# A change to a kernel

A Trainium2 kernel in raw Bass. Each change is traced through the code before it is run; then its result is given, and at the end why.

## The inputs

From the reference program:

~~~python
D_MODEL = 1024
BATCH = 1
SEQ = 512
DEPTH = 2
HEAD_DIM = 64
FOX_HEADS = 8
NSA_HEADS = 8
NSA_KV_HEADS = 2
NSA_GROUP = NSA_HEADS // NSA_KV_HEADS
CMP_BLOCK = 32
CMP_STRIDE = 16
CMP_HIDDEN = 4 * HEAD_DIM
SEL_BLOCK = 64
SEL_TOPK = 16
WINDOW = 512
Q_BLOCK = 128
ROPE_THETA = 500000.0
ROPE_DIM = HEAD_DIM // 4
D_FF = 4 * D_MODEL
RMS_EPS = 1e-6
FORGET_BIAS_INIT = 3.0
FORCE_SCORE = 1e6
NEG_BIG = -1e30
FOX_W = FOX_HEADS * HEAD_DIM
NSA_W = NSA_HEADS * HEAD_DIM
KV_W = NSA_KV_HEADS * HEAD_DIM
SPLITS = (FOX_W, FOX_W, FOX_W, FOX_HEADS, NSA_W, 6 * KV_W, 3 * NSA_HEADS, D_MODEL, D_MODEL)
D_IN = sum(SPLITS)
GRID_W = 64
ROPE_THETA_2 = 10000.0
EPS = 1e-6
PLE_DIM = 256
MLA_HEADS = 8
MLA_Q_LORA = 256
MLA_KV_LORA = 128
MLA_NOPE = 64
MLA_ROPE = 32
MLA_V = 64
GLA_HEADS = 4
GLA_DK = 64
GLA_DV = 128
GLA_GATE_RANK = 16
GLA_GATE_NORM = 16.0
GLA_CHUNK = 64
GQA_HEADS = 16
GQA_KV_HEADS = 4
GQA_HEAD_DIM = 64
N_EXPERTS = 16
EC_CAPACITY_FACTOR = 2
EXPERT_FF = 1024
def setup_inputs(seed=0):
    out = dict(first_inputs(seed))
    for name, value in second_inputs(seed + 1).items():
        if name != "x":
            out[name + "_2"] = value
    return out
def setup_inputs(seed=0):
    import zlib
    import numpy as np
    out = dict(_drawn_inputs(seed))
    spreads = {}
    factors = {'norm_mix': 5.205,
     'b_forget': 3.276,
     'cmp_pos': 8.0,
     'cmp_b1': 8.0,
     'cmp_b2': 6.051,
     'norm_mlp': 3.282,
     'mla_q_norm_2': 8.0,
     'mla_kv_norm_2': 8.0,
     'gla_gate_b_fwd_2': 8.0,
     'gla_gate_w_bwd_2': 3.178,
     'gla_gate_b_bwd_2': 8.0,
     'gla_norm_2': 8.0,
     'gqa_q_norm_2': 8.0,
     'gqa_k_norm_2': 8.0,
     'ple_gate_b_2': 8.0}
    for name, (base, spread) in spreads.items():
        noise = np.random.default_rng([zlib.crc32(name.encode()), seed]).standard_normal(out[name].shape)
        drawn = base * np.exp(spread * noise) if base else spread * noise
        out[name] = __import__('jax').numpy.asarray(drawn.astype(out[name].dtype))
    for name, factor in factors.items():
        out[name] = (out[name] * factor).astype(out[name].dtype)
    return out
~~~

## The kernel

This version passes the check below. Parts that the changes do not touch are left out, as marked.

~~~python
from contextlib import ExitStack, contextmanager
import itertools
import numpy as np
import concourse.bass as bass
from concourse import mybir
F32 = mybir.dt.float32
F32R = mybir.dt.float32r
U32 = mybir.dt.uint32
ALU = mybir.AluOpType
ACT = mybir.ActivationFunctionType
AX = mybir.AxisListType
P = 128
T = 512
TT = T // P
D = 1024
# ... lines 16 to 23 left out
HD = 64
# ... lines 25 to 67 left out
SEMS = Names(banks=[], now=0, used=[])
MOST_NAMES = 48
@contextmanager
def stage(nc, label, names, clear=()):
    bank = SEMS.banks[SEMS.now]
    SEMS["now"] ^= 1
    sems = dict(zip(names.split(), bank, strict=False))
# ... lines 75 to 84 left out
        self.hi, self.lo = hi, lo
# ... lines 86 to 91 left out
    empty.hi, empty.lo = made.hi, made.lo
# ... lines 93 to 107 left out
def out(rows, cols, mm, a=None, v=None, behind=0, run=None, bank=None, first=True, final=True, needs=None):
    return Names(rows=rows, cols=cols, mm=mm, a=a, v=v, behind=behind, run=run, bank=bank, first=first, final=final, needs=needs)
def tile(kc, n, load, outs, fence=False, raw=False):
    return Names(kc=kc, n=n, load=load, outs=outs, fence=fence, raw=raw)
def flips(C, src, dst, n=DC, halves=False):
    return Names(C=C, src=src, dst=dst, n=n, rms=None, halves=halves)
# ... lines 114 to 116 left out
    rows = norm_rows_of(ring)
    return Names(C=C, src=lambda i, j: rows[:, i, j * P:(j + 1) * P], dst=h, n=DC,
                 halves=False, rms=Names(gain=gain))
# ... lines 120 to 122 left out
def gemm(nc, label, ps, ring, tiles, pre=0, nxt=(), lead=None, also=(), side=None, banks=NB, idle=None):
# ... lines 124 to 127 left out
    with ExitStack() as ctx:
# ... lines 129 to 141 left out
        last = [sum(len(os) for os in outs_of[:n + 1]) for n in range(len(tiles))]
# ... lines 143 to 157 left out
        bank = [k % banks if o.bank is None else o.bank for k, o in enumerate(outs)]
        before = [max((j for j in range(k) if bank[j] == bank[k] and (outs[j].a or outs[j].v)), default=None) for k in range(len(outs))]
        names = "out_done hi_done split evac_a evac_v chain_a chain_v also flipped lead_hi lead_done"
        with stage(nc, label, f"{names} {side.names}" if side else names, clear=ready) as (block, s):
            s.update(done_a=done_a, done_v=done_v)
            @block.sync
            def _(sp):
                if side:
                    side.sp(sp, s)
                for n, t in enumerate(tiles[:n_w]):
# ... lines 168 to 173 left out
                    if n >= RING:
                        sp.wait_ge(s.split, splits(n - RING))
                        if tiles[n - RING].raw:
                            sp.wait_ge(s.out_done, last[n - RING])
# ... lines 178 to 192 left out
            def _(pe):
# ... lines 194 to 234 left out
                if idle is not None:
                    rounded = idle()
                    pe.wait_ge(s.evac_v, done_v[max(j for j in range(len(outs)) if bank[j] == 0)])
# ... lines 238 to 240 left out
            def _(act):
                chain = Chain(act, s.chain_a)
                def split(n):
# ... lines 244 to 257 left out
                    if last_in_home(n) is not None:
                        act.wait_ge(s.out_done, last[last_in_home(n)])
# ... lines 260 to 268 left out
                for n in range(len(tiles)):
                    for m in ahead_of(n):
                        split(m)
                    for k in range(last[n] - len(outs_of[n]), last[n]):
# ... lines 273 to 275 left out
                        if o.a:
                            act.wait_ge(s.out_done, k + 1)
                            o.a(act, ps[0:o.rows, bank[k], 0:o.cols], Names(chain=chain, s=s, k=k, done_a=done_a, done_v=done_v)).then_inc(s.evac_a, 1)
# ... lines 279 to 281 left out
            def _(dve):
# ... lines 283 to 312 left out
                for n in range(len(tiles)):
                    for m in ahead_of(n):
                        split(m)
                    for k in range(last[n] - len(outs_of[n]), last[n]):
# ... lines 317 to 319 left out
                        if o.v:
# ... lines 321 to 324 left out
                            o.v(dve, ps[0:o.rows, bank[k], 0:o.cols], Names(chain=chain, s=s, k=k, done_a=done_a, done_v=done_v)).then_inc(s.evac_v, 1)
# ... lines 326 to 332 left out
    return out(rows, T, [m for j, k in enumerate(ks) for m in products(w[:, j, c0:c0 + rows], acts[:, k, :])], **evac)
def tm(w, acts, i, c0, cols, ks, **evac):
    return out(P, cols, [m for j, k in enumerate(ks) for m in products(acts[:, k, i * P:(i + 1) * P], w[:, j, c0:c0 + cols])], **evac)
# ... lines 336 to 379 left out
def attention(nc, label, ps, C, groups, kind, oT, ring, nxt, cmp=None, scratch=None):
# ... lines 381 to 398 left out
    with ExitStack() as ctx:
# ... lines 400 to 413 left out
        with stage(nc, label, names) as (block, s):
# ... lines 415 to 427 left out
            def _(pe):
# ... lines 429 to 491 left out
                def cmp_flip():
                    pe.wait_ge(s.c_normed, 1)
                    for a in range(2):
                        for i in range(TT):
                            mm = pe.transpose(ps[:, 6 + a, i * P:(i + 1) * P], pc[:, a, i, :, :].rearrange("p r n -> p (r n)"), C.ident[:, :])
# ... lines 497 to 512 left out
            def _(act):
                def exponentials(u):
# ... lines 515 to 521 left out
                    for a in range(2):
                        act.activation(probs[:, u % (LAG + 1), a, 0:n], ps[:, S_BANK + 2 * (u % 2) + a, 0:n], ACT.Exp,
                                       bias=top[:, u % 8, a:a + 1], accum_out=total[:, u % 8, a:a + 1],
# ... lines 525 to 630 left out
def log_sigmoid(act, dve_ready, act_chain, z, t):
    act_chain.link(act.activation(t, z, ACT.Abs))
    act_chain.link(act.activation(t, t, ACT.Exp, scale=-1.0))
    act.activation(t, t, ACT.Ln, bias=1.0).then_inc(dve_ready, 1)
def first_tiles(w_in):
    return [tile(DC, 256, lambda slot, n=n: [(slot, W(w_in, DC, COL_QB + 256 * n, 256))], None) for n in range(2)]
def block1_layer(nc, ps, ring, C, x, I, l, pre, nxt):
    with ExitStack() as ctx:
# ... lines 639 to 644 left out
        with ExitStack() as c2:
# ... lines 646 to 692 left out
            with ExitStack() as c3:
# ... lines 694 to 697 left out
                for c in range(4):
                    groups.append(Names(chunk=c, qk=lambda a, c=c: (qa[rows(a), c, :], ka[rows(a), c, :]),
                                        v=lambda a, kb, c=c: va[:, kb, 128 * c + 64 * a:128 * c + 64 * a + 64],
                                        bias=lambda a, n, c=c: (sel[rows(a), 2 * c + a, :], negc[rows(a), 0:n]), gate=None, cmp=None, sharp=None))
                for c in range(4):
                    for b, kk in ((1, ksd), (2, kwd)):
                        groups.append(Names(chunk=4 + c, qk=lambda a, c=c, kk=kk: (qb[rows(a), c, :], kk[rows(a), c // 2, :]),
                                            v=lambda a, kb, c=c, b=b: vsw[:, kb, (b - 1) * 128 + c // 2 * 64:(b - 1) * 128 + c // 2 * 64 + 64],
                                            bias=None, gate=lambda a, i, c=c, b=b: g[:, i, 6 * c + 3 * a + b:6 * c + 3 * a + b + 1],
# ... lines 707 to 710 left out
        with ExitStack() as c2:
# ... lines 712 to 714 left out
            w_out = residual_tiles(I["w_out"][l], mixed, DC, added(x), needs=lambda q: 8 * q + 7)
# ... lines 716 to 726 left out
def feed_forward(nc, ctx, ps, ring, C, x, w_up, w_down, gain, nxt):
# ... lines 728 to 735 left out
    SUMS, MEAN, STD, RSTD = range(4)
# ... lines 737 to 740 left out
    st, rows = C.norm_st, norm_rows_of(ring)
    SUM_A, SUM_B, BIAS, ROOT = range(4)
    names = "out_done hi_done split taken squared a_hi a_lo combined copied first_added added t1 t2 t3 t4 flipped lead_hi lead_done ones m_squared m_mean m_root m_inverse diag spread kept n_squared n_bias n_std n_rstd n_scaled"
# ... lines 744 to 769 left out
    with stage(nc, "mlp", names, clear=ready) as (block, s):
        @block.sync
        def _(sp):
            for m in range(QUARTERS):
                if m:
                    last = m - 1
                    for n, (t, slot) in enumerate(zip(up_of(w_up, m), slots(m))):
                        if n == 0:
                            sp.wait_ge(s.split, splits(last, X2))
                            sp.wait_ge(s.t4, last + 1)
                        elif n == 1:
                            sp.wait_ge(s.split, splits(last, Y2))
                            sp.wait_ge(s.t2, last + 1)
                            sp.wait_ge(s.t3, last + 1)
                        elif n == 2:
                            sp.wait_ge(s.split, splits(last, X3))
                        else:
                            sp.wait_ge(s.split, splits(last, X4))
# ... lines 788 to 801 left out
        def _(pe):
# ... lines 803 to 839 left out
            for j in range(DC):
                for i in range(TT):
                    mm = pe.transpose(ps[:, j, i * P:(i + 1) * P], x[:, i, j * P:(j + 1) * P], C.ident[:, :])
# ... lines 843 to 857 left out
        def _(act):
# ... lines 859 to 875 left out
            def square(m, j):
                act.wait_ge(s.taken, took(m, j // 2, j % 2))
                act.activation(u[:, j, :], u[:, j, :], ACT.Square).then_inc(s.squared, 1)
# ... lines 879 to 888 left out
            def copy(m):
                for i in range(2):
                    act.wait_ge(s.out_done, outs(m, X1, i))
                    if m:
                        act.wait_ge(s.added, 6 * m)
# ... lines 894 to 903 left out
            for i in range(TT):
                act.activation(u[:, 2 * i:2 * i + 2, :].rearrange("p a n -> p (a n)"), x[:, i, :], ACT.Square, accum_out=small[:, SUMS, i:i + 1]).then_inc(s.m_squared, 1)
# ... lines 906 to 949 left out
            for i in range(2):
                act.wait_ge(s.taken, took(m, Y2, i))
                act.activation(u[:, 2 * i:2 * i + 2, :].rearrange("p a n -> p (a n)"), x[:, i, :], ACT.Square, accum_out=st[:, SUM_A, i:i + 1]).then_inc(s.n_squared, 1)
                act.wait_ge(s.n_squared, i + 1)
                act.activation(st[:, ROOT, i:i + 1], st[:, SUM_A, i:i + 1], ACT.Sqrt, scale=1.0 / D, bias=C.eps[:, :]).then_inc(s.n_std, 1)
            for i in (2, 3):
                act.wait_ge(s.added, 6 * m + 1 + i)
                act.activation(u[:, 2 * i, :], x[:, i, 512:1024], ACT.Square, accum_out=st[:, SUM_A, i:i + 1]).then_inc(s.n_squared, 1)
            for i in (2, 3):
                act.wait_ge(s.taken, took(m, X4, i - 2))
                act.activation(u[:, 2 * i + 1, :], x[:, i, 0:512], ACT.Square, accum_out=st[:, SUM_B, i:i + 1]).then_inc(s.n_squared, 1)
                act.wait_ge(s.n_squared, i + 3)
                act.wait_ge(s.n_bias, 1)
                act.activation(st[:, ROOT, i:i + 1], st[:, SUM_B, i:i + 1], ACT.Sqrt, scale=1.0 / D, bias=st[:, BIAS, i:i + 1]).then_inc(s.n_std, 1)
        @block.vector
        def _(dve):
# ... lines 966 to 981 left out
            def first_mix(m, half):
                k1, k2 = slice(2 * half, 2 * half + 2), slice(4 + 2 * half, 6 + 2 * half)
                dve.wait_ge(s.a_lo, 14 * m + (10 if half else 6))
                dve.tensor_tensor(u[:, k2, 256:512], u[:, k1, 256:512], u[:, k2, 256:512], ALU.subtract).then_inc(s.combined, 1)
            def other_mixes(m, half):
                k1, k2 = slice(2 * half, 2 * half + 2), slice(4 + 2 * half, 6 + 2 * half)
                n = 8 * m + 4 * half
# ... lines 989 to 1002 left out
            def sum_up(m, n):
                for i in range(2):
# ... lines 1005 to 1007 left out
                    else:
                        dve.wait_ge(s.added, 6 * m + i + 1)
# ... lines 1010 to 1029 left out
            def pass_on(m, n, i0, c, sign):
                for i in range(2):
                    d = x[:, i0 + i, 512 * c:512 * c + 512]
                    dve.wait_ge(s.taken, took(m, n, i))
                    dve.tensor_tensor(d, d, v[:, i, :], sign).then_inc(s.added, 1)
# ... lines 1035 to 1055 left out
            for i in range(TT):
                dve.tensor_scalar(diag[:, i, :], C.ident[:, :], small[:, RSTD, i:i + 1], None, ALU.mult).then_inc(s.diag, 1)
            lo(0, 3)
            dve.wait_ge(s.kept, 1)
            for m in range(QUARTERS):
# ... lines 1061 to 1112 left out
                dve.wait_ge(s.added, 6 * m + 2)
# ... lines 1114 to 1124 left out
                dve.wait_ge(s.added, 6 * m + 6)
# ... lines 1126 to 1149 left out
def residual_tiles(w, actT, chunks, add, row0=0, needs=None, pairwise=False):
    held, quarters = [], chunks // 4
    def piece(w, c, i, q, **more):
        return out(P, 512, [m for j in range(4) for m in products(actT[:, 4 * q + j, i * P:(i + 1) * P], w[:, j, :])],
                   bank=4 * c + i, first=(q == 0), needs=needs(q) if needs and c == 0 and i == 0 else None, **more)
    def pieces(w, c, q):
        if pairwise and c == 1:
# ... lines 1157 to 1159 left out
            rest = [out(P, 512, [m for k in range(8) for m in products(actT[:, k, i * P:(i + 1) * P], held[k // 4][:, k % 4, :])],
                        bank=4 * c + i, **add(i, c)) for i in (2, 3)]
# ... lines 1162 to 1165 left out
def added(x, alpha=None):
# ... lines 1167 to 1174 left out
def opening(nc, C, x, ring, I, columns, gains, nxt):
    rows, st = norm_rows_of(ring), C.norm_st
    with ExitStack() as ctx:
        later = ctx.enter_context(sbuf(nc, "later_f32", [P, 2 * P + HD], F32))
        cmp = ctx.enter_context(sbuf(nc, "cmp_f32", [P, TT, 32], F32))
        with stage(nc, "n0", "x_in0 x_in1 x_in2 x_in3 columns_in tables_in squared std rstd scaled copied") as (block, s):
            x_in = [s.x_in0, s.x_in1, s.x_in2, s.x_in3]
            tables = [(C.ident[:, :], I["c_ident"]), (later[:, :], I["c_later"]), (cmp[:, :, :], I["c_cmp_neg"]), (C.heads, I["c_heads"]),
# ... lines 1183 to 1195 left out
            def _(act):
                act.wait_ge(s.columns_in, 16)
                act.activation(st[:, 2, 0:1], C.eps[:, :], ACT.Sqrt)
                for i in range(TT):
                    act.wait_ge(x_in[i], 16)
                    act.activation(rows[:, i, :], x[:, i, :], ACT.Square, accum_out=st[:, 0, i:i + 1]).then_inc(s.squared, 1)
                    act.wait_ge(s.squared, i + 1)
                    act.activation(st[:, 1, i:i + 1], st[:, 0, i:i + 1], ACT.Sqrt, scale=1.0 / D, bias=C.eps[:, :]).then_inc(s.std, 1)
                act.wait_ge(s.tables_in, 16 * len(tables))
                for dst, src in ((C.ident_r[:, :], C.ident[:, :]), (C.later[:, :], later[:, :]), (C.marks[:, :], C.heads), (C.cmp_neg[:, :, :], cmp[:, :, :])):
# ... lines 1206 to 1222 left out
def layer_norm_beside(nc, ctx, C, x, gain_dram, bias_dram, label):
    FRONT, BACK = 4, 10
    rows = ctx.enter_context(sbuf(nc, f"{label}_rows", [P, 2, D], F32))
# ... lines 1226 to 1248 left out
    def row(i, both=True):
# ... lines 1250 to 1253 left out
    def deviation(i):
        def go(act, s):
            act.wait_ge(s.l_moments, i + 1)
            act.activation(st[:, i, 2:3], st[:, i, 1:2], ACT.Sqrt, bias=C.eps[:, :]).then_inc(s.l_std, 1)
# ... lines 1258 to 1267 left out
    rows = [(t.fb, I["b_forget"][l].rearrange("(h a) -> h a", a=1))]
# ... lines 1269 to 1296 left out
def prepare_beside(ps, C, I, fg, g, kvc, negc, rotated, sga, sgb, tail, small, small_loads):
# ... lines 1298 to 1357 left out
    def flip_gates(pe, s):
        pe.wait_ge(s.evac_a, s.done_a[OUT_NARROW])
        for t in range(TT):
            mm = pe.transpose(ps[:, FLIP_BANK, t * 32:(t + 1) * 32], fg[:, t * P:(t + 1) * P], C.ident[0:32, 0:32])
# ... lines 1362 to 1367 left out
    def flip_hidden(pe, s):
        pe.wait_ge(s.evac_a, s.done_a[OUT_CMP_END])
        pe.wait_ge(s.gates_done, 1)
        for n in range(2):
            mm = pe.transpose(ps[:, FLIP_BANK, n * P:(n + 1) * P], h_tm[:, n * P:(n + 1) * P], C.ident[:, :])
# ... lines 1373 to 1389 left out
    def forget(act, s):
# ... lines 1391 to 1393 left out
        c.link(act.activation(fz, fg[0:H1, :], ACT.Identity, bias=fb))
# ... lines 1395 to 1400 left out
    def keep_keys(act, s):
        act.wait_ge(s.k_done, 1)
        act.wait_ge(s.zeroed, 5)
        act.activation(kcmp[:, :, 0:N_CMP], ps[:, K_BANK, 0:2 * N_CMP].rearrange("p (g n) -> p g n", g=2), ACT.Identity, bias=b2k).then_inc(s.k_kept, 1)
    def forget_done(act, s):
        act.wait_ge(s.f_done, 1)
    def make_blocks(dve, s):
# ... lines 1408 to 1410 left out
        for a in range(2):
            for n in range(2):
                v = kvc[:, 2 * a + n, :].rearrange("p (m t two) -> p t m two", t=8, two=2)
                for half in range(2):
                    ins = dve.tensor_tensor(blk[:, a, 8 * half:8 * half + 8, n * N_CMP:(n + 1) * N_CMP], v[:, :, half:half + N_CMP, 0],
                                            pos[:, a, 8 * half:8 * half + 8].unsqueeze(2).broadcast_to([P, 8, N_CMP]), ALU.add)
# ... lines 1417 to 1448 left out
    side.update(kcmp=kcmp, vcmp=vcmp, h_tm=h_tm, blk=blk, b1=b1)
    return side
def sums_norm(nc, label, ps, C, jobs, add, back, ring=None, nxt=()):
    n_jobs, m = len(jobs), back.shape[0]
    with ExitStack() as ctx:
# ... lines 1454 to 1456 left out
        with stage(nc, label, "squared ones_ready summed std inverse split spread scaled") as (block, s):
# ... lines 1458 to 1462 left out
            def _(act):
                for n, (x, _) in enumerate(jobs):
                    if n >= 4:
                        act.wait_ge(s.summed, n - 3)
                    act.activation(sq[:, n % 4, :], x, ACT.Square).then_inc(s.squared, 1)
                act.activation(back_r[:, :, :], back, ACT.Copy).then_inc(s.ones_ready, 1)
                act.wait_ge(s.summed, n_jobs)
                act.activation(r[:, 0, :], ps[0:m, 0, :], ACT.Sqrt, bias=C.eps[0:m, :]).then_inc(s.std, 1)
# ... lines 1471 to 1482 left out
            def _(pe):
                for n in range(n_jobs):
                    pe.wait_ge(s.squared, n + 1)
                    pe.matmul(ps[0:m, 0, :], add[:, n, :], sq[:, n % 4, :], start=(n == 0), stop=(n == n_jobs - 1)).then_inc(s.summed, 1)
# ... lines 1487 to 1493 left out
def even_beside(nc, ctx, ps, C, I, x, ring, n_split, cq, ckv, cs, gq, gk, lr, og, small, gains, add, back):
# ... lines 1495 to 1529 left out
    def square_queries(act, s):
# ... lines 1531 to 1533 left out
        act.activation(squares[0], chunks[0], ACT.Square).then_inc(s.e_squared, 1)
        act.wait_ge(s.evac_v, s.done_v[1])
        act.activation(squares[1], chunks[1], ACT.Square).then_inc(s.e_squared, 1)
    def square_keys(act, s):
        act.wait_ge(s.evac_a, s.done_a[2])
        act.activation(squares[2], chunks[2], ACT.Square).then_inc(s.e_squared, 1)
    def gate(act, s, c, d):
        act.wait_ge(s.e_z, at(c, d) + 1)
        act.activation(la[:, at(c, d), :], ps[:, SUM_BANK + (at(c, d) + 1) % 4, :], ACT.Identity, bias=gb[:, d, c:c + 1]).then_inc(s.e_gate, 1)
# ... lines 1543 to 1553 left out
    def roots_and_gates(act, s):
        act.wait_ge(s.e_summed, 3)
        act.activation(roots[:, 0, :], ps[0:2, SUM_BANK, :], ACT.Sqrt, bias=C.eps[0:2, :]).then_inc(s.e_std, 1)
        for n in range(3):
            gate(act, s, n // 2, n % 2)
    def sigmoids(act, s):
# ... lines 1560 to 1565 left out
        for n in range(4):
            act.activation(spare[:, n, :], spare[:, n, :], ACT.Ln, bias=1.0).then_inc(s.e_log, 1)
# ... lines 1568 to 1648 left out
    def flip(*ns):
        def go(pe, s):
            for n in ns:
                pe.wait_ge(s.e_mixed, n + 1)
                for i in range(TT):
                    mm = pe.transpose(ps[:, FLIP_BANK + n, i * P:(i + 1) * P], spare[:, n, i * P:(i + 1) * P], C.ident[:, :])
# ... lines 1655 to 1685 left out
    side.update(qg=qg, kg=kg, kut=cum[:, :, :].rearrange("p (c d) t -> p c d t", c=2), dec=dec)
    return side
def gla(nc, ps, ring, C, I, G, v, r, og, nxt):
    nch = T // GC
    with ExitStack() as ctx:
# ... lines 1691 to 1702 left out
        with stage(nc, "gs", "mask_in norm_in zeroed grown updated scored masked mixed out_done squares reduced std inverse weighted silu") as (block, s):
# ... lines 1704 to 1757 left out
            def _(act):
                act.activation(r[:, :, :], r[:, :, :], ACT.Silu).then_inc(s.silu, 1)
                act.activation(sm[:, 3, 0, 0:1], C.eps[:, :], ACT.Sqrt)
                for i in range(TT):
                    act.wait_ge(s.out_done, i + 1)
                    act.activation(sg[:, i, :], ps[:, O_BANK_G + i, :], ACT.Square).then_inc(s.squares, 1)
                    act.wait_ge(s.reduced, i + 1)
                    act.activation(sm[:, 1, i, :], sm[:, 0, i, :], ACT.Sqrt, scale=1.0 / 128, bias=C.eps[:, :]).then_inc(s.std, 1)
            @block.vector
            def _(dve):
# ... lines 1768 to 1777 left out
                for m, (step, d) in enumerate(updates):
# ... lines 1779 to 1782 left out
                    for c in range(2):
                        for a in range(2):
                            rows, cols = slice(64 * a, 64 * a + 64), slice(128 * a, 128 * a + 128)
                            last = dve.scalar_tensor_tensor(st[rows, d, c, to, cols], st[rows, d, c, n, cols],
                                                            dec[rows, c, d, n:n + 1], ps[rows, m % 2, 256 * c + 128 * a:256 * c + 128 * a + 128], ALU.mult, ALU.add)
                    last.then_inc(s.updated, 1)
                    if m in behind:
                        keep(behind.index(m))
                dve.wait_ge(s.silu, 1)
# ... lines 1792 to 1887 left out
def even_mixer(nc, outer, ps, ring, C, I, x, mixT, og, nxt):
    w_in, w_uq, w_ukv = I["w_in_even_2"][0], I["w_uq_2"][0], I["w_ukv_2"][0]
    E = EVEN
    with ExitStack() as ctx:
# ... lines 1892 to 1931 left out
        groups = [Names(chunk=c, qk=lambda a, c=c: (qh[:, 2 * c + a, :], kh[:, 2 * c + a, :]),
                        v=lambda a, kb, c=c: vm[:, kb, HD * (2 * c + a):HD * (2 * c + a) + HD], bias=None, gate=None, cmp=None, sharp=None) for c in range(4)]
# ... lines 1934 to 1937 left out
def odd_mixer(nc, ps, ring, C, I, x, mixT, nxt):
    w_in = I["w_in_odd_2"][0]
    with ExitStack() as ctx:
# ... lines 1941 to 1965 left out
        groups = [Names(chunk=c, qk=lambda a, c=c: (q[rows(a), c, :], k[rows(a), c // 2, :]),
                        v=lambda a, kb, c=c: v[:, kb, HD * (c // 2):HD * (c // 2) + HD], bias=None, gate=None, cmp=None,
# ... lines 1968 to 1970 left out
def heads_beside(nc, ctx, ps, C, I, q, k, rq):
# ... lines 1972 to 1975 left out
    before = [sum(x.shape[1] for x, _ in turning[:n]) for n in range(len(turning) + 1)]
# ... lines 1977 to 1987 left out
    q_sums = [ps[:, bank, 64:128].rearrange("p (i h) -> p i h", i=TT) for bank in (SUM_BANK, FLIP_BANK)]
    def query(c):
        def a(e, p, st):
# ... lines 1991 to 1994 left out
            return e.activation(sq[:, c % 4, :], p, ACT.Square)
# ... lines 1996 to 2016 left out
    def square_keys(act, s):
# ... lines 2018 to 2021 left out
        for m in range(4):
            act.activation(sq[:, m, :], k[:, m, :], ACT.Square).then_inc(s.n_squared, 1)
# ... lines 2024 to 2048 left out
    def root_keys(act, s):
        act.wait_ge(s.n_summed, 1)
        act.activation(rk[:, :, :], k_sums, ACT.Sqrt, scale=1.0 / HD, bias=C.eps[:, :]).then_inc(s.n_std, 1)
    def root_queries(g):
        def go(act, s):
            act.wait_ge(s.n_summed, g + 2)
            act.activation(rq[:, :, 4 * g:4 * g + 4], q_sums[g % 2][:, :, 4 * g:4 * g + 4], ACT.Sqrt, bias=ones[:, 2:3]).then_inc(s.n_std, 1)
# ... lines 2056 to 2064 left out
    def flip_keys(pe, s):
        pe.wait_ge(s.n_inverse, 1)
        for i in range(TT):
            mm = pe.transpose(ps[0:8, FLIP_BANK, i * P:(i + 1) * P], rk[:, i, :], C.ident[:, :])
# ... lines 2069 to 2121 left out
    side.update(query=query)
    return side
ROUTE_A, ROUTE_B = 6, 7
def route_beside(nc, ctx, ps, C, x, xT, pt, pT, pb, I, iota, pos, aff_s, E, i):
# ... lines 2126 to 2160 left out
    def logits_by_token(pe, s):
        pe.wait_ge(s.taken, 1)
        for t in range(TT):
            mm = pe.transpose(ps[:, ROUTE_B, t * NE:(t + 1) * NE], affT[:, t * P:(t + 1) * P], C.ident[0:NE, 0:NE])
        mm.then_inc(s.logits, 1)
    def affinities_by_expert(pe, s):
        pe.wait_ge(s.aff_done, 1)
        for t in range(TT):
            mm = pe.transpose(ps[0:NE, ROUTE_A, t * P:(t + 1) * P], aff[:, t, :], C.ident[:, :])
        mm.then_inc(s.aff_flipped, 1)
    def places_by_token(pe, s):
        pe.wait_ge(s.placed, 1)
        for t in range(TT):
            mm = pe.transpose(ps[:, ROUTE_B, t * NE:(t + 1) * NE], work[:, 1, t * P:(t + 1) * P], C.ident[0:NE, 0:NE])
        mm.then_inc(s.back, 1)
    def p_by_feature(pe, s):
        pe.wait_ge(s.pt_in, 16)
        pe.wait_ge(s.pos_done, 1)
        for j in range(2):
            for t in range(TT):
                mm = pe.transpose(ps[:, ROUTE_A + j, t * P:(t + 1) * P], pt[:, t, j * P:(j + 1) * P], C.ident[:, :])
# ... lines 2182 to 2281 left out
def gather(pe, ps, bank, x, E, j):
    for t in range(TT):
        mm = pe.matmul(ps[:, bank + j // 4, j % 4 * P:j % 4 * P + P], x[:, t, pairs_of(j)], E.sel_now[:, t, :], start=(t == 0), stop=(t == TT - 1))
    return mm
def take_rows(act, ps, bank, E, b):
    return act.activation(E.xe[:, :, 4 * b:4 * b + 4, :], ps[:, bank + b, :].rearrange("p (j a c) -> p a j c", j=4, a=2), ACT.Copy)
def experts(nc, ps, ring, C, w1, w3, w2, acc, x, iota, pos, aff_s, E, i, gain, bias, store=None, nxt=()):
    order = (w1, w3, w2)
    quarters = D // 256
# ... lines 2291 to 2297 stand in the diff
            return ctx.enter_context(sbuf(nc, f"{name}{i}", shape, dt))
        gate, hid, hidT = sb("gate", [P, 2, 512]), sb("hid", [P, 2, 512]), sb("hidT", [P, DC, P])
        selT_now, g_now = sb("selT_now", [P, T], F32R), sb("g_now", [P, 1])
        xe, sel_now, pos_now, aff_now = (E[n] for n in ("xe", "sel_now", "pos_now", "aff_now"))
        ye = pair(nc, ctx, f"ye{i}", [P, D])
        rows, y, st = sb("ln2_rows", [P, 2, D]), sb("ln2_y", [P, TT, D]), sb("ln2_st", [P, 6, TT])
        junk = sb("ln2_junk", [P, TT, D])
        SUM, LESS_MEAN, SQUARES, STD, RSTD, UNREAD = range(6)
        def col(row, t):
            return st[:, row, t:t + 1]
        ready = ring.sets[ring.now] + E.ready
        ring.now ^= 1
        slots = RING + AHEAD
        def slot(n):
# ... lines 2312 to 2317 stand in the diff
                turn(it)
            turn(turns - 1)
        def first(it):
            return isinstance(it, int) and it == 0
        def last(it):
            return isinstance(it, int) and it == turns - 1
        names = "tiles_done y_half pos_staged aff_staged selected sel_flipped selT_done weighed g_done gathered xe_done silu hid_done flipped hidT_done ye_hi ye_done scattered added n_rows n_sum n_mean n_squares n_std n_rstd n_less n_done stored"
        with stage(nc, f"ex{i}", names, clear=ready) as (block, s):
            def tiles_done(it, n):
                return it * per + n + 1
            @block.sync
            def _(sp):
# ... lines 2330 to 2338 left out
                with sp.Fori(0, turns - 1) as it:
                    turn(it, per)
                turn(turns - 1, per - slots)
                for n, dram in enumerate((gain, bias)):
                    sp.dma_start(rows[:, n, :], dram.rearrange("(a n) -> a n", a=1).broadcast_to([P, D])).then_inc(s.n_rows, 16)
                for j, t in enumerate(nxt[:RING]):
                    sp.wait_ge(s.tiles_done, tiles_done(turns - 1, per - slots + j))
# ... lines 2346 to 2353 left out
            def _(pool):
# ... lines 2355 to 2358 left out
                def turn(it):
                    if not last(it):
# ... lines 2361 to 2367 left out
            def _(pe):
# ... lines 2369 to 2371 left out
                        if j == DC - 1:
                            mm.then_inc(s.gathered, 1)
                def flip_selection(it):
                    if not first(it):
                        pe.wait_ge(s.added, it * SC)
                    for t in range(TT):
                        mm = pe.transpose(ps[:, TR_BANK, t * P:(t + 1) * P], sel_now[:, t, :], C.ident[:, :])
                    mm.then_inc(s.sel_flipped, 1)
                    if not first(it):
                        pe.wait_ge(s.aff_staged, it)
# ... lines 2382 to 2391 stand in the diff
                    for m in range(pairs):
                        q = m % quarters
                        if m == 0 and not first(it):
                            pe.wait_ge(s.xe_done, it * 2)
                        if m == W2_PAIR:
                            if not last(it):
# ... lines 2398 to 2403 stand in the diff
                            for half in range(2):
                                for j in range(4):
                                    mm = pe.transpose(ps[:, TR_BANK + half, j * P:(j + 1) * P], hid[:, half, pairs_of(j)], C.ident[:, :])
# ... lines 2407 to 2412 stand in the diff
                            pe.wait_ge(ready[n % slots], it * (16 * per // slots) + 16 * (n // slots + 1))
                        bank = (H1_BANK, H3_BANK, Y_BANK)[m // quarters]
                        by_half = [(kk, half) for half in range(2) for kk in range(2)]
                        for kk, half in by_half if m == pairs - 1 else sorted(by_half):
                            k = 2 * q + kk
                            for a in range(2):
                                rows = slice(a * CAP, (a + 1) * CAP)
                                lhsT = xe[:, a, k, :] if m < W2_PAIR else hidT[:, k, rows]
                                mm = pe.matmul(ps[rows, bank + half, :], lhsT, slot(2 * m + a)[:, kk, 512 * half:512 * half + 512],
                                               start=(k == 0), stop=(k == DC - 1))
                                if kk == 1 and half == 1:
# ... lines 2424 to 2426 left out
                        if m < quarters and not first(it):
                            if m == 0:
                                pe.wait_ge(s.ye_done, it * 2)
                                pe.wait_ge(s.selT_done, it)
                            for n in (2 * m, 2 * m + 1):
                                if n >= 2:
                                    pe.wait_ge(s.added, it * SC - SC + n - 1)
                                scatter(n)
                        if m == quarters:
                            flip_selection(it)
                in_turns(pe, turn)
                pe.wait_ge(s.selT_done, turns)
                pe.wait_ge(s.hid_done, turns)
# ... lines 2440 to 2446 stand in the diff
                    act.wait_ge(s.gathered, it)
                    for b in range(2):
                        take_rows(act, ps, H1_BANK, E, b).then_inc(s.xe_done, 1)
                def turn(it):
                    act.wait_ge(s.tiles_done, tiles_done(it, 2 * quarters - 1))
                    if not first(it):
                        act.wait_ge(s.hid_done, it)
                    act.activation(gate[:, :, :], ps[:, H1_BANK:H1_BANK + 2, :], ACT.Silu).then_inc(s.silu, 1)
                    act.wait_ge(s.sel_flipped, it + 1)
                    act.activation(selT_now[:, :], ps[:, TR_BANK, :], ACT.Copy).then_inc(s.selT_done, 1)
                    act.wait_ge(s.flipped, it + 1)
                    act.activation(hidT[:, :, :], ps[:, TR_BANK:TR_BANK + 2, :].rearrange("p b (j c) -> p (b j) c", j=4), ACT.Copy).then_inc(s.hidT_done, 1)
                    if not last(it):
                        take(it + 1)
                    act.wait_ge(s.g_done, it + 1)
                    for half in range(2):
                        if half:
                            act.wait_ge(s.tiles_done, tiles_done(it, per - 1))
                        else:
                            act.wait_ge(s.y_half, it * 2 + 2)
                        act.activation(ye.hi[:, 512 * half:512 * half + 512], ps[:, Y_BANK + half, :], ACT.Copy, scale=g_now[:, :]).then_inc(s.ye_hi, 1)
# ... lines 2468 to 2481 stand in the diff
            def _(dve):
                def select_next(it):
                    dve.wait_ge(s.pos_staged, it)
                    select(dve, E, iota).then_inc(s.selected, 1)
                def add(count, n, bank=None):
                    dve.wait_ge(s.scattered, count)
                    d = acc[:, n // 2, 512 * (n % 2):512 * (n % 2) + 512]
                    dve.tensor_tensor(d, d, ps[:, TR_BANK + n % 2 if bank is None else bank, :], ALU.add).then_inc(s.added, 1)
                def turn(it):
                    if not first(it):
                        for n in range(SC):
                            add(it * SC - SC + n + 1, n)
# ... lines 2494 to 2498 left out
                    if not last(it):
                        select_next(it + 1)
                    dve.wait_ge(s.silu, it + 1)
# ... lines 2502 to 2505 left out
                    for half in range(2):
                        cols = slice(512 * half, 512 * half + 512)
                        dve.wait_ge(s.ye_hi, it * 2 + half + 1)
                        dve.scalar_tensor_tensor(ye.lo[:, cols], ps[:, Y_BANK + half, :], g_now[:, :],
                                                 ye.hi[:, cols].bitcast(F32), ALU.mult, ALU.subtract).then_inc(s.ye_done, 1)
                in_turns(dve, turn)
                def last_add(half, t):
                    n = 2 * t + half
                    dve.wait_ge(s.added, (turns - 2) * SC + n + 1)
                    add((turns - 1) * SC + TT * half + t + 1, n, LAST_BANKS[half][t])
                def mean(t):
                    dve.wait_ge(s.n_sum, t + 1)
# ... lines 2518 to 2540 stand in the diff
        cols = slice(512 * n, 512 * n + 512)
        mm = [m for j in range(4) for m in products(xT[0][:, 4 * q + j, t * P:(t + 1) * P], w[:, j, :])]
        bank = (4 * n + t) % ROUTE_A
        if q == 0:
            return out(P, 512, mm, bank=bank, final=False)
        mm.append((C.marks[:, n:n + 1].broadcast_to([P, P]), pb[0][:, :]))
        return out(P, 512, mm, bank=bank, first=False, **to(acc[0][:, t, cols], "A", 1.0, ACT.Sigmoid))
    def embed(w, hf, t):
        cols = slice(512 * hf, 512 * hf + 512)
        def v(e, p, st):
            g = acc[0][:, t, cols]
# ... lines 2552 to 2554 left out
        return out(P, 512, [m for k in range(2) for m in products(pT[0][:, k, t * P:(t + 1) * P], w[:, k, cols])], v=v)
# ... lines 2556 to 2559 left out
def block2_layer(nc, ps, ring, C, x, I, i, store, nxt):
    late = {n: [] for n in ("xT", "pT", "pb", "acc")}
    ple = ple_tiles(I, i, late["xT"], late["pT"], late["pb"], C, x, late["acc"])
    with ExitStack() as ctx:
        mixT = Pair(None, None)
        w_o = residual_tiles(I["w_o_2"][i], mixT, DC, added(x, ALPHA), pairwise=True)
# ... lines 2566 to 2575 left out
    with ExitStack() as ctx:
        def sb(name, shape, c=ctx):
            return c.enter_context(sbuf(nc, f"{name}{i}", shape, F32))
        acc = sb("acc", [P, TT, D])
# ... lines 2580 to 2585 left out
        with ExitStack() as c2:
            xT, pT = pair(nc, c2, f"xT{i}", [P, DC, T]), pair(nc, c2, f"pT{i}", [P, 2, T])
            pb = c2.enter_context(sbuf(nc, f"pb{i}", [P, 512], F32R))
            for n, tensor in (("xT", xT), ("pT", pT), ("acc", acc), ("pb", pb)):
# ... lines 2590 to 2593 left out
        experts(nc, ps, ring, C, I["w1_2"][i], I["w3_2"][i], I["w2_2"][i], acc, x, iota, pos, aff_s, E, i, I["ln2_g_2"][i], I["ln2_b_2"][i], store, nxt)
def build(nc, I, result, sizes=None):
    with ExitStack() as ctx:
        def sb(name, shape):
            return ctx.enter_context(sbuf(nc, name, shape, F32))
        SEMS.update(banks=[[ctx.enter_context(nc.semaphore(f"stage{a}_{n}")) for n in range(MOST_NAMES)] for a in range(2)], now=0, used=[])
        ps = ctx.enter_context(nc.psum_tensor("ps", [P, NB, BANK], F32))
# ... lines 2601 to 2604 left out
        C = Names(gains=[gains[:, DC * n:DC * n + DC] for n in range(2 * DEPTH + 1)], ident=sb("ident", [P, P]), ones=sb("ones", [P, HD]), cmp_row=columns[:, 0:1], eps=columns[:, 1:2], rstd=columns[:, 4:8],
# ... lines 2606 to 2621 left out
def swap(n, starts, half):
    m = np.zeros((n, n), np.float32)
    for a in starts:
        for j in range(half):
            m[a + half + j, a + j] = -1.0
            m[a + j, a + half + j] = 1.0
    return m
def constants():
    q = np.arange(P)
    c = {"c_ident": np.eye(P), "c_ones": np.ones((P, P)), "c_heads": q[:, None] % LO == np.arange(H1)[None, :]}
    r, row, last = q[:, None] % HD, q[None, :], q[:, None] % HD == HD - 1
    first, second = (row == r) & ~last, np.where(last, row < HD, row == HD + r)
    c["c_later"] = np.concatenate([first, second, np.where(last | (row[:, 0:HD] > r), NEG, 0.0)], 1)
# ... lines 2635 to 2644 left out
    for n, rot, rows, starts, size in ((2, 32, list(range(16)) * 8, (0, 32, 64, 96), P), (3, 64, list(range(32)) * 4, (0, 64), P)):
        ax = rot // 2
        base = np.float32(10000.0) ** (-np.arange(0, ax, 2, dtype=np.float32) / np.float32(ax))
        row, col = np.arange(T) // 64, np.arange(T) % 64
        cr, sr = rope_tables(row, base, list(range(len(base))) + [len(base)])
        cc, sc = rope_tables(col, base, list(range(len(base))))
# ... lines 2651 to 2657 left out
        add = np.zeros((P, len(row_of), m), np.float32)
# ... lines 2659 to 2681 left out
~~~

## The check

Each version is built for the chip and then run in the instruction-level simulator with its race detector on. The run must end, and the outputs must be finite and agree with the reference within bounds. A version can fail by a data race, a semaphore race, a deadlock, NaN or inf, wrong values, a read of memory that it has not written, or a refusal by the build. The simulator fills memory that was never written with NaN and refuses most reads of bytes that still belong to an earlier tile.

## Change 1, to the kernel above

~~~diff
--- before.py
+++ after.py
@@ -2291,7 +2291,8 @@
     pairs, turns, W2_PAIR = quarters * len(order), NE // 2, 2 * quarters
     per = 2 * pairs
     H1_BANK, H3_BANK, TR_BANK, Y_BANK = 0, 2, 4, 6
-    LAST_BANKS = ((4, 5, 0, 1), (2, 3, 6, 7))
+    LAST_BANKS = ((0, 2, 4, 6), (1, 3, 5, 7))
+    ON_PE = 2
     SC = 2 * TT
     with ExitStack() as ctx:
         def sb(name, shape, dt=F32):
@@ -2312,6 +2313,10 @@
             n = n % slots
             home, first = (ring.slots, 0) if n < RING else (E.front, RING)
             return home[:, n - first, :].rearrange("p (k n) -> p k n", k=2)
+        def summed(t):
+            if t < ON_PE:
+                return ps[:, LAST_BANKS[0][t]:LAST_BANKS[0][t] + 2, :].rearrange("p b c -> p (b c)")
+            return acc[:, t, :]
         def in_turns(eng, turn):
             turn(0)
             with eng.Fori(1, turns - 1) as it:
@@ -2382,10 +2387,14 @@
                     for t in range(TT):
                         mm = pe.matmul(ps[:, TR_BANK + 1, 0:2], sel_now[:, t, :], aff_now[:, t, :], start=(t == 0), stop=(t == TT - 1))
                     mm.then_inc(s.weighed, 1)
-                def scatter(n, bank=None):
+                def sums_so_far(t):
+                    pe.wait_ge(s.added, (turns - 1) * SC)
+                    for half in range(2):
+                        pe.matmul(ps[:, LAST_BANKS[half][t], :], C.ident[:, :], acc[:, t, 512 * half:512 * half + 512], start=True, stop=False)
+                def scatter(n, bank=None, onto=False):
                     t, half = n // 2, n % 2
                     bank = TR_BANK + n % 2 if bank is None else bank
-                    pe.matmul(ps[:, bank, :], selT_now[:, t * P:(t + 1) * P], ye.hi[:, 512 * half:512 * half + 512], start=True, stop=False)
+                    pe.matmul(ps[:, bank, :], selT_now[:, t * P:(t + 1) * P], ye.hi[:, 512 * half:512 * half + 512], start=not onto, stop=False)
                     pe.matmul(ps[:, bank, :], selT_now[:, t * P:(t + 1) * P], ye.lo[:, 512 * half:512 * half + 512],
                               start=False, stop=True).then_inc(s.scattered, 1)
                 def turn(it):
@@ -2398,6 +2407,9 @@
                                 pe.wait_ge(s.selected, it + 1)
                                 pe.wait_ge(s.silu, it + 1)
                                 gather_next(range(DC // 2))
+                            if last(it):
+                                pe.wait_ge(s.silu, it + 1)
+                                sums_so_far(0)
                             pe.wait_ge(s.hid_done, it + 1)
                             pe.wait_ge(s.selT_done, it + 1)
                             pe.wait_ge(s.g_done, it + 1)
@@ -2407,6 +2419,8 @@
                             mm.then_inc(s.flipped, 1)
                             if not last(it):
                                 gather_next(range(DC // 2, DC))
+                            else:
+                                sums_so_far(1)
                             pe.wait_ge(s.hidT_done, it + 1)
                         for a in range(2):
                             n = 2 * m + a
@@ -2440,7 +2454,7 @@
                 for half in range(2):
                     pe.wait_ge(s.ye_done, turns * 2 - 1 + half)
                     for t in range(TT):
-                        scatter(2 * t + half, LAST_BANKS[half][t])
+                        scatter(2 * t + half, LAST_BANKS[half][t], onto=t < ON_PE)
             @block.scalar
             def _(act):
                 def take(it):
@@ -2468,14 +2482,17 @@
                 in_turns(act, turn)
                 act.activation(col(UNREAD, 0), C.eps[:, :], ACT.Sqrt)
                 def total(t):
-                    act.wait_ge(s.added, (turns - 1) * SC + TT + t + 1)
-                    act.activation(junk[:, t, :], acc[:, t, :], ACT.Copy, accum_out=col(SUM, t)).then_inc(s.n_sum, 1)
+                    if t < ON_PE:
+                        act.wait_ge(s.scattered, (turns - 1) * SC + TT + t + 1)
+                    else:
+                        act.wait_ge(s.added, (turns - 1) * SC + TT - 2 * ON_PE + t + 1)
+                    act.activation(junk[:, t, :], summed(t), ACT.Copy, accum_out=col(SUM, t)).then_inc(s.n_sum, 1)
                 total(0)
                 for t in range(TT):
                     if t + 1 < TT:
                         total(t + 1)
                     act.wait_ge(s.n_mean, t + 1)
-                    act.activation(junk[:, t, :], acc[:, t, :], ACT.Square, bias=col(LESS_MEAN, t), accum_out=col(SQUARES, t)).then_inc(s.n_squares, 1)
+                    act.activation(junk[:, t, :], summed(t), ACT.Square, bias=col(LESS_MEAN, t), accum_out=col(SQUARES, t)).then_inc(s.n_squares, 1)
                     act.wait_ge(s.n_squares, t + 1)
                     act.activation(col(STD, t), col(SQUARES, t), ACT.Sqrt, scale=1.0 / D, bias=C.eps[:, :]).then_inc(s.n_std, 1)
             @block.vector
@@ -2518,23 +2535,21 @@
                     dve.tensor_scalar(col(LESS_MEAN, t), col(SUM, t), -1.0 / D, None, ALU.mult).then_inc(s.n_mean, 1)
                     dve.wait_ge(s.n_mean, t + 1)
                 def centre(t):
-                    dve.scalar_tensor_tensor(y[:, t, :], acc[:, t, :], col(LESS_MEAN, t), rows[:, 0, :], ALU.add, ALU.mult).then_inc(s.n_less, 1)
+                    dve.scalar_tensor_tensor(y[:, t, :], summed(t), col(LESS_MEAN, t), rows[:, 0, :], ALU.add, ALU.mult).then_inc(s.n_less, 1)
                 def finish(t):
                     dve.wait_ge(s.n_std, t + 1)
                     dve.reciprocal(col(RSTD, t), col(STD, t)).then_inc(s.n_rstd, 1)
                     dve.wait_ge(s.n_rstd, t + 1)
                     dve.wait_ge(s.n_less, t + 1)
                     dve.scalar_tensor_tensor(x[:, t, :], y[:, t, :], col(RSTD, t), rows[:, 1, :], ALU.mult, ALU.add).then_inc(s.n_done, 1)
-                for t in range(TT):
+                for t in range(ON_PE, TT):
                     last_add(0, t)
-                last_add(1, 0)
-                last_add(1, 1)
                 dve.wait_ge(s.n_rows, 32)
                 for t in range(TT):
                     mean(t)
                     centre(t)
-                    if t + 2 < TT:
-                        last_add(1, t + 2)
+                    if t + ON_PE < TT:
+                        last_add(1, t + ON_PE)
                     finish(t)
 def ple_tiles(I, i, xT, pT, pb, C, x, acc):
     def gate(w, n, q, t):
~~~

### Trace

**Step 1. Hunks.**
- H1: `LAST_BANKS` becomes `((0, 2, 4, 6), (1, 3, 5, 7))`; `ON_PE = 2`.
- H2: `summed(t)` gives PSUM banks 0-1 (t=0), 2-3 (t=1), else `acc[:, t, :]`.
- H3: `sums_so_far(t)` waits on `added`, then runs two identity matmuls of `acc` into PSUM; `scatter` gets `start=not onto`.
- H4: last turn, `m == W2_PAIR`: waits on `silu`, then `sums_so_far(0)`, banks 0, 1.
- H5: last turn, after `flipped`: `sums_so_far(1)`, banks 2, 3.
- H6: final scatters go to the new banks, with `onto` for t<2.
- H7: ScalarE `total` has new waits on `scattered` and `added`; Copy and Square read `summed(t)`.
- H8: VectorE `centre` reads `summed(t)`; `last_add` remains only for t = 2, 3.

**Step 2. Numbers.** TT=4, SC=8, quarters=4, W2_PAIR=8, pairs=12. With 16 experts turns=8, so the last `it` is 7 and `(turns - 1) * SC` = 56.

**Step 3. Can `pe.wait_ge(s.added, 56)` be met?** PE issues scatters in turns 1..7 at m=0..3, eight per turn, so 56 in all, before m=8 of turn 7. VectorE adds at the head of its turn 7 with `add(it * SC - SC + n + 1, n)`, counts 49..56, each needing only `scattered`. `added` reaches 56 without anything PE does after m=3, and the same wait orders the read of `acc` behind its last writers.

**Step 4. Are banks 0-1 free for `sums_so_far(0)`?** ScalarE's Silu reads `ps[:, H1_BANK:H1_BANK + 2, :]` and increments `silu`; PE waits for `silu` ≥ 8. `take(7)` read these banks in turn 6, and PE waited for `xe_done` ≥ 14 at m=0. Both ScalarE readers are done. VectorE's lines 2502 to 2505, which increment `hid_done`, are left out; their PSUM operands cannot be read here.

**Step 5. Banks 2-3 for `sums_so_far(1)`.** It follows `pe.wait_ge(s.hid_done, it + 1)`, which covers the step that forms `hid` from the H3 result. The W2 matmuls write only banks 6-7 and the transposes banks 4-5, so no `start=True` lands on banks 0-3 between seed and final scatter. Each seed writes all 128 partitions × 512 columns with `start=True`, and the `onto` scatters accumulate on set bits.

**Step 6. Legality of the new matmul.** `C.ident` is F32 from `sb("ident", [P, P])`, `acc` is F32, the output is one bank of 512 fp32 columns. Both operands are SBUF and share a dtype. The group mixes an F32 matmul with F32R ones and stays open across other groups in other banks; the Trainium skill does not say that either is refused. This stays a small build risk.

**Step 7. Final scatters.** Half 0: t=0..3 go to banks 0, 2, 4, 6, `scattered` 57..60. Half 1: banks 1, 3, 5, 7, `scattered` 61..64. Half 0 waits for `ye_done` ≥ 15, half 1 for ≥ 16.
- Bank 6 was read by ScalarE (`ye.hi`, half 0) and then by VectorE after `ye_hi`; `ye_done` 15 follows both. Bank 7 is covered likewise by 16.
- Banks 4-5 were read for `hidT` (PE waited on `hidT_done`), for `selT_now` (`selT_done` ≥ 8) and for the weights (`g_done`).
- While half 0 writes banks 0, 2, 4, 6, the engines may still read bank 7, a different bank.

**Step 8. The new `added` counts.** VectorE order: `last_add(0, 2)` gives 57, `last_add(0, 3)` 58, `last_add(1, 2)` 59 (loop trip t=0), `last_add(1, 3)` 60 (trip t=1). `total(2)` waits for 56+4−4+2+1 = 59 and `total(3)` for 60, which match. `total(0)` waits for `scattered` ≥ 61 (bank 1 written, bank 0 at 57) and `total(1)` for 62. The `add` counts are 59, 60, 63, 64 on banks 4, 6, 5, 7, matching step 7. The inner waits `(turns - 2) * SC + n + 1` are at most 56 and already met.

**Step 9. Deadlock in the norm tail?** ScalarE runs total(0), total(1), waits `n_mean` 1, Square(0), Sqrt(0), total(2) on `added` 59. VectorE runs mean(0), centre(0), `last_add(1, 2)` (59), finish(0) on `n_std` 1, mean(1), centre(1), `last_add(1, 3)` (60), finish(1). ScalarE's total(3) comes after Sqrt(1) and needs 60, which VectorE posts before finish(1). Every wait is fed by an earlier instruction on the other side; no cycle forms.

**Step 10. Do two engines meet on banks 0-1?** ScalarE's Copy in total(0) ends before VectorE starts, through `n_sum` ≥ 1 in `mean(0)`. Then:
- ScalarE: `act.wait_ge(s.n_mean, t + 1)`, then Square reads `summed(0)`.
- VectorE: `dve.wait_ge(s.n_mean, t + 1)`, then `centre(0)` reads `summed(0)`.

Both are released by the same value, `n_mean` = 1. `centre` does not wait on `n_squares`, and the Square does not wait on `n_less`; `n_std` is awaited only in `finish`, after `centre`. In the passing code both read `acc` in SBUF, where two readers are harmless. Now both read banks 0-1 on all 128 partitions. The Trainium skill, page "PSUM — Partial Sum Buffer", states that two engines on one bank and quadrant at once raise a collision error, and that this includes a ScalarE read against a VectorE read. ScalarE may be held a little by total(1), but no semaphore orders the pair. The suspicion stands: an unordered PSUM bank conflict.

**Step 11. The same at t=1.** Square(1) and `centre(1)` both start on `n_mean` = 2 and both read banks 2-3. total(1), the earlier reader, is ordered by `n_sum` ≥ 2. For t=2, 3 the operands are SBUF again and the pair does no harm.

**Step 12. Remaining operands.** `summed(t)` spans two adjacent banks, 1024 fp32 contiguous per partition, within ScalarE's 4K PSUM free size. `centre` has one PSUM tensor input, one SBUF tensor and an SBUF pointer scalar, inside VectorE's limit of one PSUM tensor input. `acc[:, 0:2, :]` misses the last contribution, but the printed readers of those rows now use `summed`.

**Step 13. Removed blocks.** `last_add(0, 0)`, `(0, 1)`, `(1, 0)`, `(1, 1)` carried waits on `scattered` and `added`. VectorE's view of banks 0-1 now runs through `scattered` 61 → total(0) → `n_sum` 1 → mean(0) → `n_mean`, a complete chain against PE's writes. It does nothing for the pair in step 10.

**Step 14. Forecast.** Counts, values and waits against PE hold. The fault that remains is the unordered ScalarE/VectorE read of banks 0-1, then 2-3, missing its ordering on every schedule. It is read against read, so it depends on the detector counting such a pair as a bank conflict; the hardware rule does. A build refusal of the mixed group would come earlier but has no stated rule behind it. The expected result is a data race at `centre(0)` against Square(0).

Verdict before the run: it fails with a data race (chance of passing: 27 in 100).

### Result

The version failed with a data race.

~~~text
PsumBankConflict: PSUM bank conflict (core 0): Activation READ(ps) and the earlier DVE READ(ps) both use PSUM bank 0, partitions 0-31, and nothing orders them: the earlier instruction is DVE instruction #1633 and engine Activation is only synchronized with DVE instructions through #1632.
Prior Instruction I-18392 : DVE TensorScalarPtr wait:S[stage1_21]>=1 out=[dt.float32@ln2_y0_197_set:[[4096, 128], [1, 1024]]] in=[dt.float32@ps_set:[[4096, 128], [1, 1024]], dt.float32@ln2_st0_198_set+4:[[24, 128], [1, 1]], dt.float32@ln2_rows0_196_set:[[2048, 128], [1, 1024]]] op0=AluOpType.add reverse0=False op1=AluOpType.mult reverse1=False apply_transpose=False is_tensor_scalar_addr=False is_scalar_tensor_tensor=True is_tensor_tensor_scan=False negate_second_output=False  update:S[stage1_25]++1
Current Instruction I-18258 : ACT Activation wait:S[stage1_21]>=1 out=[dt.float32@ln2_junk0_199_set:[[4096, 128], [1, 1024]], dt.float32@ln2_st0_198_set+8:[[24, 128], [1, 1]]] in=[dt.float32@ps_set:[[4096, 128], [1, 1024]], dt.float32@ln2_st0_198_set+4:[[24, 128], [1, 1]], 1, 0] func=ActivationFunctionType.Square  update:S[stage1_22]++1
~~~

## Trying a fix

Steps 10 and 11 found this. I-18392 is `centre(0)`, I-18258 is Square(0), both released by `stage1_21`, `n_mean`, at 1. A repair can order each pair for t < `ON_PE`; waiting on `n_squares` (`stage1_22`) in `centre` covers both and leaves the SBUF trips alone.

~~~diff
--- before.py
+++ after.py
@@ -2536,4 +2536,6 @@
                     dve.wait_ge(s.n_mean, t + 1)
                 def centre(t):
+                    if t < ON_PE:
+                        dve.wait_ge(s.n_squares, t + 1)
                     dve.scalar_tensor_tensor(y[:, t, :], summed(t), col(LESS_MEAN, t), rows[:, 0, :], ALU.add, ALU.mult).then_inc(s.n_less, 1)
                 def finish(t):
~~~

The Square of each PSUM trip now completes before `centre` reads the same banks. No cycle forms: Square(0) needs `n_mean` 1 and `scattered` 62; Square(1) follows total(2), whose `added` 59 VectorE posts on trip 0, and needs `n_mean` 2, posted before `centre(1)`. ScalarE waits on `n_squares` between increments, so the count is ordered. The remaining risk is a later fault hidden by the first, in values or in a left-out line; it weighs little. Chance of passing: 90 in 100.

The patched version passed the check.

The run confirms that the two engines' reads of banks 0-1 and of banks 2-3 are now ordered and that no cycle forms; the patched version was not run on a chip. The patch cures the fault with one wait, for t < `ON_PE`. It gives up the overlap of `centre` with the Square on those trips, and nothing of the change. Another place to mend is ScalarE: a wait on `n_less` before the Square.

## Why change 1 failed

The rule comes from the Trainium skill, page "PSUM — Partial Sum Buffer": two engines on one bank and quadrant at once collide, reads against reads included. In the kernel before the change the same unordered pair read `acc` in SBUF, where that rule does not apply.

A chip would be harmed whenever the two reads overlap: that page reports status 1004 and, mostly, wrong data for colliding readers.

The trace in hindsight. Step 10 decided it, and it holds.

The result settles step 14's doubt: the detector counts read against read. It also settles step 6's: the build accepted the identity matmuls.

Step 11's second conflict, on banks 2-3 at t = 1, is not reported because the message stops at t = 0. The patched version removes it with the same wait.

Steps 4, 5 and 7 rested on left-out lines: that no VectorE read of banks 0-1 is still open after `silu`, that `hid_done` covers the read of banks 2-3, and that `g_done` covers bank 5. Step 2 took `NE` as 16 from the reference. The patched version keeps these waits and passed, which supports them for the simulator only.

To carry over. When a change moves an operand from SBUF to PSUM, list every engine that accesses it and check that waits order each pair of accesses by different engines to one bank and quadrant, two reads included. Two readers released by the same semaphore value are not ordered against each other by that value.
